# A change to a kernel

A Trainium2 kernel in raw Bass. Each change is traced through the code before it is run; then its result is given, and at the end why.

## The inputs

From the reference program:

~~~python
D_MODEL = 1024
BATCH = 1
SEQ = 256
DEPTH = 2
GRID_W = 64
CTX_LEN = 256
EPS = 1e-6
M_HEADS = 4
M_DH = D_MODEL // M_HEADS
M_WIDTH = M_HEADS * M_DH
M_CHUNK = 128
A_HEADS = 8
A_DH = D_MODEL // (2 * A_HEADS)
A_WIDTH = A_HEADS * 2 * A_DH
Q_BLOCK = 128
ROPE_BASE = 10000.0
H_WIDTH = D_MODEL
H_EMB = 33
H_FFN = 64
H_DECAY_MIN_PCT = 0.3
H_DECAY_MAX_PCT = 1.5
SHORT_CONV = 3
N_EXPERTS = 32
N_GROUPS = 4
TOPK_GROUPS = 1
TOP_K = 2
D_EXPERT = 512
MOE_BLOCK = 128
IN_SPLITS = (M_WIDTH, M_WIDTH, M_WIDTH, M_WIDTH, 4 * M_HEADS,
             A_WIDTH, A_WIDTH, A_WIDTH,
             H_WIDTH, H_WIDTH, H_WIDTH,
             3 * D_MODEL)
D_IN = sum(IN_SPLITS)
kernel_name = 'hybrid_mlstm_diffattn_hyena_moe_dit'
~~~

The reference program's inputs, by name, type and shape:

~~~text
x: float32 [1, 256, 1024]
c: float32 [1, 1024]
ctx: float32 [1, 256, 1024]
c_ctx: float32 [1024]
mod_w: float32 [2, 1024, 6144]
mod_b: float32 [2, 6144]
norm1_g: float32 [2, 1024]
norm2_g: float32 [2, 1024]
w_in: float32 [2, 1024, 13328]
merge_b: float32 [2, 3072]
m_conv_w: float32 [2, 3, 2048]
m_conv_b: float32 [2, 2048]
m_gate_b: float32 [2, 16]
m_norm_g: float32 [2, 256]
a_qnorm_g: float32 [2, 64]
a_knorm_g: float32 [2, 64]
a_lambda: float32 [2, 4, 64]
a_subln_g: float32 [2, 128]
h_conv_w: float32 [2, 3, 3072]
h_conv_b: float32 [2, 3072]
h_ffn_w1: float32 [2, 33, 64]
h_ffn_b1: float32 [2, 64]
h_ffn_w2: float32 [2, 64, 64]
h_ffn_b2: float32 [2, 64]
h_ffn_w3: float32 [2, 64, 2048]
h_freq: float32 [2, 64]
h_decay: float32 [2, 2048]
h_bias: float32 [2, 1024]
w_br_m: float32 [2, 1024, 1024]
w_br_a: float32 [2, 1024, 1024]
w_br_h: float32 [2, 1024, 1024]
w_out: float32 [2, 1024, 1024]
router_w: float32 [1024, 32]
router_b: float32 [32]
e_w1: float32 [2, 32, 1024, 512]
e_w3: float32 [2, 32, 1024, 512]
e_w2: float32 [2, 32, 512, 1024]
~~~

## The kernel

This version passes the check below. Parts that the changes do not touch are left out, as marked.

~~~python
import math
from contextlib import ExitStack, contextmanager
import numpy as np
import concourse.bass as bass
from concourse import mybir
P = 128
D = 1024
KC = D // P
SEQ = 256
NTOK = 2 * SEQ
DEPTH = 2
EPS = 1e-6
M_HEADS, M_DH = 4, 256
A_HEADS, A_DH = 8, 64
N_EXP, N_GRP, D_EXP, TOP_K = 32, 4, 512, 2
# ... lines 16 to 18 left out
SLOT = 128
# ... lines 20 to 23 left out
I32 = mybir.dt.int32
# ... lines 25 to 28 left out
AX = mybir.AxisListType
# ... lines 30 to 72 left out
class Chain:
    def __init__(self, eng, sem, base=0):
        self.eng, self.sem, self.base, self.n = eng, sem, base, 0
    def then(self, ins):
# ... lines 77 to 82 left out
        self.A = A
# ... lines 84 to 100 left out
        last = pe.matmul(out, lhs(k), rhs(k), start=(k == 0), stop=(k == n - 1))
# ... lines 102 to 109 left out
def split_accumulate(pe, out, lhs, rhs, n, before=None):
# ... lines 111 to 116 left out
        last = pe.matmul(out, l_hi, r_lo, start=False, stop=(k == n - 1))
# ... lines 118 to 125 left out
    at = {2: (132, 140), 1: (164, 172), 0: (178, 186)}[branch][s]
    return halves(K, at, at + 4, KC * P, KC)
def value_weights(K, branch, s):
    at = {2: (148, 156), 1: (180, 188), 0: (170, 160)}[branch][s]
    return halves(K, at, at + 4, KC * P, KC)
def part_ahead(K, branch, part):
    s, at = ((0, slice(P, 2 * P)), (1, slice(P, 2 * P)), (0, slice(0, P)))[part]
# ... lines 133 to 144 left out
    t0, ns = spans(l)
# ... lines 146 to 152 left out
        last = pe.matmul(out, w_hi[:, k, :], K.Hlo[:, k, t0:], start=False, stop=(k == KC - 1))
# ... lines 154 to 199 left out
    A = K.A
# ... lines 201 to 205 left out
def stage_norm_filter(nc, K, l):
    first = l == 0
# ... lines 208 to 210 left out
    with stage(nc, *names) as (consts_in, late_consts_in, ones_set, tanh_done, silu_done, modulated, rows_copied, mod_turned, mod_step, layer_done, sin_in, sin_done,
# ... lines 212 to 235 left out
        rows = K.f(166, 512)
        two_pi_lo = 2 * math.pi - two_pi_hi
        K.mix_ahead = following = Ahead(nc, f"hyena{l}")
# ... lines 239 to 258 left out
        def _(pe):
# ... lines 260 to 278 left out
            def spectra(q):
                cs, ft, half = spectrum(q)
# ... lines 281 to 332 left out
        def _(v):
# ... lines 334 to 389 left out
            v.tensor_tensor(sums[:, :, D:2 * D], taps[:, :, 0:D], taps[:, :, D:2 * D], ALU.subtract).then_inc(rn_step, 1)
            v.wait_ge(rooted, 2)
            for k in range(KC):
                v.tensor_tensor(raw[:, k, :], K.X[:, k, :], rstd, ALU.mult).then_inc(scaled, 1)
# ... lines 394 to 430 left out
            for q in range(6, 8):
                cs, ft, half = spectrum(q)
                rest(q)
                v.wait_ge(spectra_done, q + 1)
                v.tensor_copy(K.spec[:, cs, ft, half * 512:half * 512 + 512], spectrum_bank(q)).then_inc(last_copied, 1)
# ... lines 436 to 439 left out
        def _(act):
            def square():
                for k in range(KC):
                    act.activation(K.H[:, k, :], K.X[:, k, :], ACT.Square).then_inc(x_squared, 1)
# ... lines 444 to 460 left out
            def keep(q):
                cs, ft, half = spectrum(q)
                act.wait_ge(spectra_done, q + 1)
                act.activation(K.spec[:, cs, ft, half * 512:half * 512 + 512], spectrum_bank(q), ACT.Copy).then_inc(copied, 1)
# ... lines 465 to 482 left out
            if first:
                act.wait_ge(modulated, FIRST_TILES)
                act.activation(rows, K.ps[:, 6, :], ACT.Copy).then_inc(rows_copied, 1)
# ... lines 486 to 519 left out
def stage_hyena(nc, K, l):
    t0, ns = spans(l)
# ... lines 522 to 524 left out
    with stage(nc, *names) as (tile_in0, tile_in1, tile_used, projected, centred, convolved, z_ready, z_turned,
# ... lines 526 to 531 left out
        K.merge_ahead = ahead = Ahead(nc, f"merge{l}2")
# ... lines 533 to 549 left out
        back = K.ps[:, 6, 0:nt]
# ... lines 551 to 587 left out
        def _(pe):
            def project(u, s, j, before=None):
                pe.wait_ge(w_split, u * 3 + (j + 1))
                if before is not None:
                    pe.wait_ge(convolved, before * 3 + j + 1)
# ... lines 593 to 618 left out
            def step(u, s, first=False):
# ... lines 620 to 641 left out
        def _(act):
            act.sem_inc(descaled, 1)
            def weight(u, s, j, used=True):
# ... lines 645 to 648 left out
                elif s == 0 and j < 2:
                    act.sem_inc(w_rounded, 1)
# ... lines 651 to 658 left out
            def centre(u, s, j):
# ... lines 660 to 666 left out
                act.activation(out, projection(j, s), ACT.Identity, scale=K.cols[:, l, bass.ds(col, 1)],
                               bias=K.cols[:, l, bass.ds(u + (C_HCB + 8 * j), 1)]).then_inc(centred, 1)
# ... lines 669 to 673 left out
            def descale(u):
                act.wait_ge(synthesised, u + 1)
                act.wait_ge(unit_out, u + 2)
                act.activation(yc, back, ACT.Copy, scale=K.rn[:, bass.ds(u, 1)]).then_inc(descaled, 1)
            def step(u, s, first=False, weights=True):
# ... lines 679 to 702 left out
        def _(v):
            v.sem_inc(unit_out, 2)
# ... lines 705 to 707 left out
            for j in range(2):
                v.wait_ge(granules_ahead.split, j + 1)
                v.sem_inc(w_split, 1)
# ... lines 711 to 726 left out
            def mix(ch, u, s):
# ... lines 728 to 736 left out
                v.tensor_tensor(yr, yr, tmp, ALU.subtract).then_inc(mixed, 1)
# ... lines 738 to 752 left out
            def step(u, s, first=False, weights=True):
# ... lines 754 to 794 left out
def stage_merge(nc, K, l, branch, first):
    t0, ns = spans(l)
    nt = ns * SEQ
    order = {2: 0, 1: 1, 0: 2}[branch]
    with stage(nc, "tile_in0", "tile_in1", "cond_in", "cond_tanh", "cond_ready", "mod_in0", "mod_in1", "modulated", "mod_step", "first_rounded", "gate_split", "w_rounded", "w_split", "y_rounded", "y_split", "projected", "tanh_done", "gated",
# ... lines 800 to 805 left out
        K.mix_ahead = following = Ahead(nc, f"mix{l}{branch}")
# ... lines 807 to 816 left out
        bank = lambda s, j: gate_bank(branch, s) + j
# ... lines 818 to 853 left out
        def _(pe):
            pe.sem_inc(merged, 2)
# ... lines 856 to 868 left out
            pe.sem_inc(projected, 1)
# ... lines 870 to 890 left out
        def _(act):
# ... lines 892 to 905 left out
            def unit(u, s, more=True):
                act.wait_ge(projected, u * 2 + 1)
                act.wait_ge(merged, u + 1)
                act.activation(th[s], K.ps[:, bank(s, 0), 0:nt], ACT.Tanh, scale=0.5,
                               bias=K.half_mb[:, l, bass.ds(u + 8 * branch, 1)]).then_inc(tanh_done, 1)
# ... lines 911 to 938 left out
        def _(v):
# ... lines 940 to 945 left out
            if presplit:
                v.wait_ge(ahead.split, 3)
                v.sem_inc(w_split, 1)
# ... lines 949 to 969 left out
            def unit(u, s, more=True):
# ... lines 971 to 988 left out
                v.scalar_tensor_tensor(out=th[s], in0=th[s], scalar=1.0, in1=K.ps[:, bank(s, 1), 0:nt], op0=ALU.add,
                                       op1=ALU.mult).then_inc(gated, 1)
                if more:
                    weights(u + 2, s)
                v.wait_ge(gated, u + 1)
# ... lines 994 to 1019 left out
def stage_out(nc, K, l):
    t0, ns = spans(l)
    nt = ns * SEQ
    with stage(nc, "tile_in0", "tile_in1", "projected", "added", "squared", "summed", "w_rounded", "w_split", "y_rounded",
# ... lines 1024 to 1044 left out
        def _(pe):
            pe.sem_inc(added, 4 * ns)
# ... lines 1047 to 1061 left out
        def _(act):
            def weights(u):
                s = u % 2
                act.wait_ge(tile_in[s], u // 2 * 16 + 16)
                if u == 0:
                    act.sem_inc(w_rounded, 1)
# ... lines 1068 to 1076 left out
            for u in range(KC // 2):
                for c in range(2):
                    act.wait_ge(added, (u * 2 + c + 5) * ns)
                    act.activation(K.H[:, u * 2 + c, t0:], K.X[:, u * 2 + c, t0:], ACT.Square).then_inc(squared, 1)
# ... lines 1081 to 1084 left out
        def _(v):
            def weights(u):
                v.wait_ge(w_rounded, u + 1)
                if u == 0:
                    v.wait_ge(tile_ahead.split, 1)
                    v.sem_inc(w_split, 1)
# ... lines 1091 to 1110 left out
def stage_attention(nc, K, l):
    t0, ns = spans(l)
# ... lines 1113 to 1120 left out
    with stage(nc, *names) as (consts_in, tile_in0, tile_in1, lam_step, lam_sum, q_projected, k_projected, v_projected,
# ... lines 1122 to 1126 left out
        K.merge_ahead = ahead = Ahead(nc, f"merge{l}1")
# ... lines 1128 to 1161 left out
        def _(pe):
# ... lines 1163 to 1227 left out
            def step(u, s, first=False, more=True):
# ... lines 1229 to 1256 left out
            pe.sem_inc(v_projected, 1)
# ... lines 1258 to 1269 left out
        def _(act):
# ... lines 1271 to 1273 left out
            def weights(u, s, j, free):
# ... lines 1275 to 1278 left out
                if free is None and j < 2:
                    act.sem_inc(w_rounded, 1)
# ... lines 1281 to 1285 left out
            def values(u, s):
# ... lines 1287 to 1313 left out
            def step(u, s, first=False, more=True, then=True):
# ... lines 1315 to 1364 left out
        def _(v):
            v.tensor_tensor(prod, K.lam4[:, l, 0:4:2], K.lam4[:, l, 1:4:2], ALU.mult).then_inc(lam_step, 1)
            v.tensor_scalar(gsub, K.cols[:, l, C_SUB:C_SUB + 1], 1.0 - lam_init, None, ALU.mult).then_inc(lam_step, 1)
            for j in range(2):
                v.wait_ge(values_ahead.split, j + 1)
                v.sem_inc(w_split, 1)
# ... lines 1371 to 1373 left out
            v.tensor_tensor(lam[:, 2:3], lam[:, 1:2], lam[:, 0:1], ALU.subtract).then_inc(lam_step, 1)
# ... lines 1375 to 1442 left out
def stage_mlstm(nc, K, l):
    t0, ns = spans(l)
# ... lines 1445 to 1451 left out
    with stage(nc, *names) as (raw_in0, raw_in1, w_rounded, w_split, qk_projected, centred, tapped, tanhed, qk_ready, v_projected,
# ... lines 1453 to 1463 left out
        first = [t0, t0, 0, 0]
# ... lines 1465 to 1469 left out
        K.merge_ahead = ahead = Ahead(nc, f"merge{l}0")
# ... lines 1471 to 1473 left out
        B, A, M, E, zero = (a[0:36, :] for a in (B_all, A_all, M_all, E_all, zero_all))
# ... lines 1475 to 1609 left out
        def _(act):
            def weights_after(h, i):
# ... lines 1612 to 1615 left out
                if g == 0:
                    act.wait_ge(gates_ahead.split, 2)
                    act.sem_inc(w_rounded, 1)
                    return
                if g >= RING:
                    sem, n = ((qk_projected, h * 4 + i + 1) if i < 4 else (v_projected, h + 1) if i < 6 else
                              (o_projected, h * 2 + i - 5))
                    act.wait_ge(sem, n)
                round_off(act, W_hi[g % RING], raw[g % 4]).then_inc(w_rounded, 1)
            def prepare(h):
                def centre(j):
# ... lines 1627 to 1630 left out
                    act.activation(qk[j][:, j % 2, first[j]:], K.ps[:, j, first[j]:], ACT.Identity,
                                   scale=K.cols[:, l, bass.ds(col, 1)],
                                   bias=K.cols[:, l, bass.ds(h * 2 + (C_MCB + 8 * (j // 2) + j % 2), 1)]).then_inc(centred, 1)
# ... lines 1634 to 1647 left out
            def values(h):
# ... lines 1649 to 1718 left out
        def _(v):
            def weights_after(h, i):
# ... lines 1721 to 1723 left out
                if n == 0:
                    v.wait_ge(gates_ahead.split, 2)
                    v.sem_inc(w_split, 1)
# ... lines 1727 to 1729 left out
            def gate_scans():
# ... lines 1731 to 1738 left out
                v.tensor_tensor(low[0:36, :], low[64:100, :], mag[64:100, :], ALU.subtract).then_inc(scan_step, 1)
# ... lines 1740 to 1747 left out
                v.tensor_tensor(A, g[0:36, :], B, ALU.subtract).then_inc(scan_step, 1)
# ... lines 1749 to 1793 left out
            def weights(h):
# ... lines 1795 to 1804 left out
                def bound(n):
# ... lines 1806 to 1812 left out
                    else:
                        v.sem_inc(bounded, 1)
# ... lines 1815 to 1888 left out
def stage_moe(nc, K, l):
    t0, ns = spans(l)
    nt = ns * SEQ
    T = nt // P
    A = TOP_K * nt
    SC = A // P
    S = SLOT // 2
# ... lines 1896 to 1903 left out
    with stage(nc, *names) as (rooted, scaled, normed, v_normed, h_split, slots_ready, rows_made, rows_copied, diags, w_ready, pt_ready, y_rounded, y_split, consts_in, logits, logits_copied, logits_turned, exped, routed, counted, h_turned,
# ... lines 1905 to 1909 left out
        up_in = [[up_in0, up_in1], [up_in2, up_in3]]
        w2_in = [w2_in0, w2_in1]
# ... lines 1912 to 1918 left out
        ys = K.f(68, KC * (A + SLOT)).rearrange("p (k t) -> p k t", k=KC)
# ... lines 1920 to 1926 stand in the diff
            sp.dma_start(*expert_tiles(K, l, e, s)[2]).then_inc(w2_in[s], 16)
        def raise_half(pe, s, i, ks):
            w = (w1, w3)[i][s]
            for k in ks:
                for h in range(2):
                    last = pe.matmul(K.ps[h * S:h * S + S, 4 * s + i, 0:HF], xg[s][:, k, :], w[:, k, h * HF:h * HF + HF],
# ... lines 1933 to 1953 left out
        with nc.Block() as block:
# ... lines 1955 to 1970 left out
            cnt, cum, start, nb, cumb, ovr, le, zero32 = (K.f(late + 0.125 * i, 32) for i in range(8))
# ... lines 1972 to 1979 left out
            i8 = tiny(5, T * 8).bitcast(U32).rearrange("p (t n) -> p t n", n=8)
# ... lines 1981 to 1986 stand in the diff
                K.early.hand_over(sp, 0, up_in[0][0])
                sp.sem_inc(up_in[0][1], 16)
                K.early.hand_over(sp, 1, w2_in0)
                for i in range(3 - ns):
                    load_up(sp, 1, 1, i)
# ... lines 1992 to 1995 left out
            def _(pe):
# ... lines 1997 to 2020 left out
                for m, n in enumerate(early_turns):
                    turn(n)
                    if ns == 2 and m == 0:
                        pe.wait_ge(logits_copied, 1)
                        pe.transpose(K.ps[:, 3, P:2 * P], logit_rows, K.ident).then_inc(logits_turned, 1)
# ... lines 2026 to 2048 left out
                for n in range(n_first):
                    gather(n)
                    if n == 0:
# ... lines 2052 to 2059 stand in the diff
            @block.scalar
            def _(act):
# ... lines 2062 to 2093 left out
            def _(v):
                ch = Chain(v, chain)
                def do(ins):
                    ch.then(ins)
                    ch.wait()
                v.wait_ge(rooted, 2)
                for k in range(KC):
                    v.tensor_tensor(K.H[:, k, t0:], K.X[:, k, t0:], rstd, ALU.mult).then_inc(scaled, 1)
# ... lines 2102 to 2110 left out
                    remainder(v, h_lo[:, i, d], turn_bank(n), h_hi[:, i, d]).then_inc(h_split, 1)
                v.wait_ge(consts_in, 16)
# ... lines 2113 to 2118 stand in the diff
                v.wait_ge(exped, 1 if ns == 2 else T)
                do(v.tensor_scalar(s_, s_, 1.0, None, ALU.add))
                do(v.reciprocal(s_, s_))
                do(v.tensor_tensor(sbias, s_, rb.rearrange("p (a e) -> p a e", a=1).to_broadcast([P, T, 32]), ALU.add))
# ... lines 2123 to 2140 left out
                io = K.iota.rearrange("p (a e) -> p a e", a=1).to_broadcast([P, T, 32])
                for j, o in enumerate((first, second)):
                    ch.then(v.tensor_tensor(o, io, i2[:, :, j:j + 1].to_broadcast([P, T, 32]), ALU.is_equal))
                ch.wait()
                v.tensor_tensor(both, first, second, ALU.add).then_inc(routed, 1)
                for n in range(2, T):
# ... lines 2147 to 2154 stand in the diff
                    do(v.tensor_tensor(prod, o, destt, ALU.mult))
                    do(v.tensor_reduce(dest[:, :, j:j + 1], prod, AX.X, ALU.add))
                for c in range(A // 512):
                    at = slice(c * 512, c * 512 + 512)
                    for i in range(T):
                        do(v.tensor_scalar(oh[:, i, at], slot_iota[:, at], dest[:, i, 0:1], None, ALU.is_equal))
                        v.scalar_tensor_tensor(out=oh[:, i, at], in0=slot_iota[:, at], scalar=dest[:, i, 1:2], in1=oh[:, i, at].bitcast(F32),
                                               op0=ALU.is_equal, op1=ALU.add).then_inc(onehot, 1)
                    if c == 0:
                        for n in range(T, 2 * T):
                            rest(n)
# ... lines 2166 to 2174 stand in the diff
                do(v.tensor_scalar(le, K.iota, eb[:, 0:1], None, ALU.is_equal))
                do(v.tensor_tensor(le, le, ovr, ALU.mult))
                do(v.tensor_reduce(eb[:, 1:2], le, AX.X, ALU.add))
                do(v.tensor_scalar(eb[:, 2:3], K.pidx, -float(S), -float(S + A), ALU.mult, ALU.add))
# ... lines 2179 to 2186 stand in the diff
                    do(v.tensor_tensor(prod, o, s_, ALU.mult))
                    do(v.tensor_reduce(wsel[:, :, j:j + 1], prod, AX.X, ALU.add))
                do(v.tensor_tensor(wsum.rearrange("p (t a) -> p t a", a=1), wsel[:, :, 0:1], wsel[:, :, 1:2], ALU.add))
# ... lines 2190 to 2197 stand in the diff
        w_raw = [tiled(K.f(44 + 2 * j, nt)) for j in range(2)]
        rows = K.f(48, 4 * nt).rearrange("p (r t) -> p r t", r=4)
        junk = [K.f(56 + 4 * n, 2 * nt) for n in range(2)]
# ... lines 2201 to 2227 stand in the diff
                    with sp.If(n > b):
                        e = sp.value_load(ints[0:1, bass.ds(b + OVER_E, 1)], min_val=0, max_val=N_EXP - 1)
# ... lines 2230 to 2246 stand in the diff
                    out = K.ps[:, (2, 6, 2, 6)[r], 0:nt]
                    pe.wait_ge(diags, (2, 2, 8, 8)[r])
                    if r >= 2:
                        pe.wait_ge(rows_copied, r - 1)
                    for hi, lo in parts:
                        last = pe.matmul(out, K.ones_r, hi.rearrange("p t n -> p (t n)"), start=True, stop=lo is None)
# ... lines 2253 to 2289 stand in the diff
                        pe.wait_ge(o_taken, b + 1)
                        raise_half(pe, 0, 0, range(KC)).then_inc(o_half, 1)
# ... lines 2292 to 2297 left out
                        lower(pe, 0).then_inc(o_down, 1)
                        pe.wait_ge(o_out, b + 1)
# ... lines 2300 to 2306 stand in the diff
                def expert(e, s, with_rows=False):
                    act.wait_ge(half_up, e + 1)
                    act.activation(th[s], K.ps[:, 4 * s, 0:HF], ACT.Tanh, scale=0.5).then_inc(tanh_done, 1)
                    if with_rows:
                        for r in range(4):
                            act.wait_ge(rows_made, r + 1)
                            act.activation(rows[:, r, :], K.ps[:, (2, 6, 2, 6)[r], 0:nt], ACT.Copy).then_inc(rows_copied, 1)
                    act.wait_ge(g_turned, e + 1)
# ... lines 2315 to 2325 stand in the diff
                        act.wait_ge(o_step, b + 1)
# ... lines 2327 to 2329 left out
                        act.wait_ge(o_down, b + 2)
# ... lines 2331 to 2341 stand in the diff
                    r = v.value_load(ints[0:1, bass.ds(e + START, 1)], min_val=0, max_val=A)
                    v.tensor_copy(xg[s], xs[:, :, bass.ds(r, S)]).then_inc(taken, 1)
                def store(e, s):
                    r = v.value_load(ints[0:1, bass.ds(e + START, 1)], min_val=0, max_val=A)
                    v.wait_ge(y_back, e + 1)
# ... lines 2347 to 2353 stand in the diff
                                                               cols.to_broadcast([P, T, P]), ALU.mult)
                    for j in range(2):
                        spread(d_dest[j], dest[:, :, j:j + 1]).then_inc(diags, 1)
                    for j in range(2):
                        spread(w_raw[j], wsel[:, :, j:j + 1]).then_inc(diags, 1)
                        spread(w_hi[j], wsel[:, :, j:j + 1]).then_inc(diags, 1)
                    v.wait_ge(diags, 6)
                    for j in range(2):
                        remainder(v, w_lo[j], w_raw[j], w_hi[j]).then_inc(diags, 1)
                def weigh(cs):
                    v.wait_ge(slots_ready, SC)
                    v.wait_ge(rows_copied, 4)
                    for c in cs:
                        if c >= 2:
                            v.wait_ge(w_ready, c - 1)
# ... lines 2369 to 2375 stand in the diff
                    if beside:
                        weigh(beside)
                    v.wait_ge(up, e + 1)
# ... lines 2379 to 2412 stand in the diff
                v.sem_inc(o_back, 1)
                with v.Fori(0, n_over) as b:
                    with v.If(n > b):
                        r = v.value_load(ints[0:1, bass.ds(b + OVER_S, 1)], min_val=0, max_val=A)
                        v.wait_ge(o_up, b + 1)
                        v.tensor_copy(xg[0], xs[:, :, bass.ds(r, S)]).then_inc(o_taken, 1)
# ... lines 2419 to 2424 left out
                                               op1=ALU.mult).then_inc(o_gated, 1)
# ... lines 2426 to 2433 stand in the diff
            banks = 6
# ... lines 2435 to 2440 left out
            def _(v):
                def place(c):
                    v.tensor_scalar(pt[:, c, :], rows[:, 0, :], slot_of[:, c:c + 1], None, ALU.is_equal).then_inc(combine_step, 1)
                    v.wait_ge(combine_step, c + 1)
                    v.scalar_tensor_tensor(out=pt[:, c, :], in0=rows[:, 1, :], scalar=slot_of[:, c:c + 1], in1=pt[:, c, :].bitcast(F32),
                                           op0=ALU.is_equal, op1=ALU.add).then_inc(pt_ready, 1)
                for c in range(SC):
                    place(c)
                    for n in (2 * c, 2 * c + 1):
                        at = slice(n % 2 * 512, n % 2 * 512 + 512)
                        v.wait_ge(y_rounded, n + 1)
                        v.scalar_tensor_tensor(out=y_lo[:, c, at], in0=K.ps[:, n % 2, :], scalar=w_slot[:, c:c + 1], in1=y_hi[:, c, at].bitcast(F32),
                                               op0=ALU.mult, op1=ALU.subtract).then_inc(y_split, 1)
# ... lines 2454 to 2489 left out
            def _(act):
                for n in range(2 * SC):
                    act.wait_ge(y_turned, n + 1)
                    act.wait_ge(w_ready, SC)
                    act.activation(y_hi[:, n // 2, n % 2 * 512:n % 2 * 512 + 512], K.ps[:, n % 2, :], ACT.Copy,
                                   scale=w_slot[:, n // 2:n // 2 + 1]).then_inc(y_rounded, 1)
def stage_result(nc, K):
    with stage(nc, "result_out") as (result_out,), nc.Block() as block:
        @block.sync
        def _(sp):
            sp.dma_start(K.A["outT"], K.X[:, :, SEQ:]).then_inc(result_out, 16)
            sp.wait_ge(result_out, 16)
            clear_left(sp)
def build(nc, A):
    K = Core(A)
    LEFT.clear()
    with ExitStack() as ctx:
        sb = lambda n, s, d=F32: ctx.enter_context(nc.sbuf_tensor(n, s, d))
# ... lines 2508 to 2518 left out
        K.f, K.r = place, rounded_at
        K.i = lambda kib, n: place(kib, n).bitcast(I32)
        K.ring = lambda s, n=3072: place(64 + 12 * s, n)
        chunked = lambda kib: K.f(kib, KC * NTOK).rearrange("p (k t) -> p k t", k=KC)
        K.X, K.H, K.Y, K.YB = chunked(0), chunked(16), chunked(32), chunked(48)
        K.dft = K.f(172, 4 * 2 * SEQ).rearrange("p (c t n) -> p c t n", c=4, t=2)
        K.spec = K.f(180, 2 * 2 * D).rearrange("p (c f n) -> p c f n", c=2, f=2)
        K.neg_m = K.f(132, 8 * NTOK).rearrange("p (r t) -> p r t", r=8)
        K.gate_cols = K.f(148, 2 * 4 * 36).rearrange("p (j t r) -> p j t r", j=2, t=4)
        K.masks = K.f(150, 2 * 2 * SEQ).rearrange("p (d b t) -> p d b t", d=2, b=2)
        K.hs = K.f(154, 4 * D).rearrange("p (t h c) -> p t h c", t=4, h=M_HEADS)
        K.og = K.YB
        K.Hhi, K.Hlo = (K.r(kib, KC * NTOK).rearrange("p (k t) -> p k t", k=KC) for kib in (16, 88))
        ident = sb("ident", [P, P]); K.ident = ident[:, :]
# ... lines 2533 to 2536 left out
        before = sb("before", [P, P]); K.before = before[:, :]
        iota = sb("iota", [P, 32]); K.iota = iota[:, :]
        cols = sb("cols", [P, DEPTH * N_COLS]); K.cols = cols[:, :].rearrange("p (l n) -> p l n", l=DEPTH)
        mod = sb("mod", [P, DEPTH * 48 * 2]); K.mod = mod[:, :].rearrange("p (j s) -> p j s", s=2)
        gain = sb("gain", [P, DEPTH * 2 * KC * 2]); K.gain = gain[:, :].rearrange("p (l h k s) -> p l h k s", l=DEPTH, h=2, s=2)
        hmb = sb("half_mb", [P, DEPTH * 24]); K.half_mb = hmb[:, :].rearrange("p (l n) -> p l n", l=DEPTH)
        rn = sb("rn", [P, KC]); K.rn = rn[:, :]
        modb = sb("modb", [P, DEPTH * 48]); K.modb = modb[:, :]
# ... lines 2545 to 2551 stand in the diff
        K.early = Early(nc, 4)
        K.first = Transfers(nc, "first_in", 12)
# ... lines 2554 to 2565 left out
def tables():
# ... lines 2567 to 2587 left out
    out["iota"] = np.tile(np.arange(32, dtype=f), (P, 1))
# ... lines 2589 to 2603 left out
def lay_out(inp):
    g = {k: np.asarray(v) for k, v in inp.items()}
    f = np.float32
    A = {"d_" + k: v for k, v in tables().items()}
# ... lines 2608 to 2654 left out
    beside = lambda at, n=P: slab([pick(at, n)])
# ... lines 2656 to 2662 left out
        A[name] = g[name].reshape(DEPTH, N_EXP, chunks, P, -1).transpose(0, 1, 3, 2, 4).reshape(DEPTH, N_EXP, P, -1)
# ... lines 2664 to 2677 left out
~~~

## The check

Each version is built for the chip and then run in the instruction-level simulator with its race detector on. The run must end, and the outputs must be finite and agree with the reference within bounds. A version can fail by a data race, a semaphore race, a deadlock, NaN or inf, wrong values, a read of memory that it has not written, or a refusal by the build. The simulator fills memory that was never written with NaN and refuses most reads of bytes that still belong to an earlier tile.

## Change 1, to the kernel above

~~~diff
--- before.py
+++ after.py
@@ -1920,7 +1920,10 @@
         dest = K.route[:, 0:2 * T].rearrange("p (t j) -> p t j", j=2)
         wsel = K.route[:, 8:8 + 2 * T].rearrange("p (t j) -> p t j", j=2)
         ints = K.ints
-        START, OVER_E, OVER_S, OVER_N = 0, 32, 48, 64
+        START, EXPERT, OVER_E, OVER_S, OVER_N = 0, 40, 80, 96, 112
+        EXTRAS = 6 if ns == 2 else 0
+        FIRST_BLOCKS, LAST_BLOCKS = N_EXP - 4 + EXTRAS, 4
+        BLOCKS = FIRST_BLOCKS + LAST_BLOCKS
         def load_up(sp, e, s, i):
             sp.dma_start(*expert_tiles(K, l, e, s)[i]).then_inc(up_in[s][i], 16)
         def load_down(sp, e, s):
@@ -1981,6 +1984,11 @@
             i2 = tiny(7, T * 2).rearrange("p (t n) -> p t n", n=2)
             wsum = tiny(8, T)
             eb = tiny(9, 8)
+            apart = lambda i, n: K.f((101 if l == 0 else 62) + 0.125 * i, n)
+            movable, over, over_upto, chosen, at_block, step = (apart(i, 32) for i in range(6))
+            in_order, upto, from_ = (apart(6 + 2 * i, 64) for i in range(3))
+            behind = [apart(12 + 0.25 * i, EXTRAS) for i in range(2)]
+            passed, zero64 = apart(13, 32 * EXTRAS).rearrange("p (e i) -> p e i", i=max(EXTRAS, 1)), apart(19, 64)
             @block.sync
             def _(sp):
                 K.early.hand_over(sp, 3, consts_in)
@@ -2052,8 +2060,8 @@
                         for m in late_turns:
                             turn(m)
                 pe.wait_ge(starts_ready, 1)
-                for j in range(2):
-                    last = pe.transpose(K.ps[0:1, 0, 128 + j * P:256 + j * P], eb[:, j:j + 1], K.ident)
+                for m, j in enumerate((0, 1, 4, 5) if EXTRAS else (0, 1)):
+                    last = pe.transpose(K.ps[0:1, 0, m * P:m * P + P], eb[:, j:j + 1], K.ident)
                 last.then_inc(starts_turned, 1)
                 for n in range(n_first, KC * A // 512):
                     gather(n)
@@ -2113,6 +2121,11 @@
                 rank = K.iota[:, 28:32]
                 do(v.tensor_scalar(g4b, rank.rearrange("p (a e) -> p a e", a=1).to_broadcast([P, T, 4]), -1.0, 32.0, ALU.mult, ALU.add))
                 do(v.memset(zero32, 0.0))
+                if EXTRAS:
+                    do(v.memset(zero64, 0.0))
+                    do(v.tensor_scalar(movable, K.iota, 1.5, None, ALU.is_gt))
+                    for i, (each, plus) in enumerate(((3.0, 5.0), (4.0, 6.0))):
+                        do(v.tensor_scalar(behind[i], K.iota[:, 0:EXTRAS], each, plus, ALU.mult, ALU.add))
                 do(v.memset(both_and_none[:, T, :], 0.0))
                 for n in range(2):
                     rest(n)
@@ -2147,8 +2160,20 @@
                     rest(n)
                 v.wait_ge(counted, 1)
                 do(v.tensor_copy(cnt, counts[:, T * 32:T * 32 + 32]))
-                do(v.tensor_tensor_scan(cum, cnt, zero32, 0.0, ALU.add, ALU.add))
-                do(v.tensor_tensor(start, cum, cnt, ALU.subtract))
+                if EXTRAS:
+                    do(v.scalar_tensor_tensor(out=over, in0=cnt, scalar=float(S), in1=movable, op0=ALU.is_gt, op1=ALU.mult))
+                    do(v.tensor_tensor_scan(over_upto, over, zero32, 0.0, ALU.add, ALU.add))
+                    do(v.scalar_tensor_tensor(out=chosen, in0=over_upto, scalar=float(EXTRAS), in1=over, op0=ALU.is_le, op1=ALU.mult))
+                    do(v.tensor_tensor(in_order[:, 0:32], cnt, chosen, ALU.mult))
+                    do(v.tensor_tensor(in_order[:, 32:64], cnt, in_order[:, 0:32], ALU.subtract))
+                    do(v.tensor_tensor_scan(upto, in_order, zero64, 0.0, ALU.add, ALU.add))
+                    do(v.tensor_tensor(from_, upto, in_order, ALU.subtract))
+                    do(v.tensor_tensor(step, from_[:, 0:32], from_[:, 32:64], ALU.subtract))
+                    do(v.tensor_tensor(step, step, chosen, ALU.mult))
+                    do(v.tensor_tensor(start, step, from_[:, 32:64], ALU.add))
+                else:
+                    do(v.tensor_tensor_scan(cum, cnt, zero32, 0.0, ALU.add, ALU.add))
+                    do(v.tensor_tensor(start, cum, cnt, ALU.subtract))
                 do(v.tensor_tensor(destt, counts[:, 0:T * 32].rearrange("p (t e) -> p t e", e=32),
                                    start.rearrange("p (a e) -> p a e", a=1).to_broadcast([P, T, 32]), ALU.add))
                 for j, o in enumerate((first, second)):
@@ -2166,9 +2191,14 @@
                 do(v.tensor_scalar(nb, cnt, float(S), None, ALU.is_gt))
                 for j in range(1, -(-(nt - S) // S)):
                     do(v.scalar_tensor_tensor(out=nb, in0=cnt, scalar=float(S + S * j), in1=nb, op0=ALU.is_gt, op1=ALU.add))
+                if EXTRAS:
+                    do(v.tensor_tensor(cum, start, cnt, ALU.add))
+                    do(v.tensor_tensor(nb, nb, chosen, ALU.subtract))
                 do(v.tensor_tensor_scan(cumb, nb, zero32, 0.0, ALU.add, ALU.add))
                 do(v.tensor_tensor(ovr, cumb, nb, ALU.subtract))
                 do(v.scalar_tensor_tensor(out=ovr, in0=ovr, scalar=float(S), in1=cum, op0=ALU.mult, op1=ALU.add))
+                if EXTRAS:
+                    do(v.scalar_tensor_tensor(out=ovr, in0=chosen, scalar=-float(S), in1=ovr, op0=ALU.mult, op1=ALU.add))
                 do(v.tensor_scalar(le, cumb, K.pidx, None, ALU.is_le))
                 do(v.tensor_reduce(eb[:, 0:1], le, AX.X, ALU.add))
                 do(v.tensor_scalar(eb[:, 0:1], eb[:, 0:1], float(N_EXP - 1), None, ALU.min))
@@ -2179,8 +2209,38 @@
                 do(v.tensor_tensor(eb[:, 1:2], eb[:, 1:2], eb[:, 2:3], ALU.add))
                 do(v.tensor_tensor(eb[:, 3:4], cumb[:, N_EXP - 1:N_EXP], K.pidx, ALU.is_gt))
                 do(v.tensor_tensor(eb[:, 1:2], eb[:, 1:2], eb[:, 3:4], ALU.mult))
-                v.tensor_scalar(eb[:, 1:2], eb[:, 1:2], float(A), None, ALU.add).then_inc(starts_ready, 1)
-                do(v.tensor_copy(ints[:, START:START + 32], start[0:1, :]))
+                do(v.tensor_scalar(eb[:, 1:2], eb[:, 1:2], float(A), None, ALU.add))
+                def sum_where(out, mask, values):
+                    do(v.tensor_tensor(step, mask, values, ALU.mult))
+                    do(v.tensor_reduce(out, step, AX.X, ALU.add))
+                def count_passed(out, values, marks):
+                    do(v.tensor_tensor(passed, values.rearrange("p (e a) -> p e a", a=1).to_broadcast([P, 32, EXTRAS]),
+                                       marks.rearrange("p (a i) -> p a i", a=1).to_broadcast([P, 32, EXTRAS]), ALU.is_ge))
+                    do(v.tensor_reduce(out, passed, AX.X, ALU.add))
+                if EXTRAS:
+                    do(v.tensor_scalar(over, chosen, -1.0, 1.0, ALU.mult, ALU.add))
+                    do(v.tensor_tensor_scan(at_block, over, zero32, 0.0, ALU.add, ALU.add))
+                    do(v.tensor_tensor(at_block, at_block, over, ALU.subtract))
+                    count_passed(step, at_block, behind[0])
+                    do(v.scalar_tensor_tensor(out=at_block, in0=step, scalar=over_upto[:, N_EXP - 1:N_EXP], in1=at_block, op0=ALU.min, op1=ALU.add))
+                    count_passed(step, at_block, behind[1])
+                    do(v.tensor_tensor(at_block, at_block, step, ALU.add))
+                    do(v.scalar_tensor_tensor(out=step, in0=over_upto, scalar=5.0, in1=at_block, op0=ALU.mult, op1=ALU.subtract))
+                    do(v.tensor_tensor(step, step, chosen, ALU.mult))
+                    do(v.tensor_tensor(at_block, at_block, step, ALU.add))
+                    do(v.tensor_scalar(le, at_block, K.pidx, None, ALU.is_equal))
+                    sum_where(eb[:, 4:5], le, K.iota)
+                    do(v.tensor_scalar(ovr, start, -float(A), None, ALU.add))
+                    sum_where(eb[:, 5:6], le, ovr)
+                    do(v.tensor_scalar(over, at_block, 1.0, None, ALU.add))
+                    do(v.scalar_tensor_tensor(out=le, in0=over, scalar=K.pidx, in1=chosen, op0=ALU.is_equal, op1=ALU.mult))
+                    do(v.tensor_scalar(ovr, cum, -float(S + A), None, ALU.add))
+                    sum_where(eb[:, 6:7], le, ovr)
+                    do(v.tensor_tensor(eb[:, 5:6], eb[:, 5:6], eb[:, 6:7], ALU.add))
+                    do(v.tensor_scalar(eb[:, 5:6], eb[:, 5:6], float(A), None, ALU.add))
+                else:
+                    do(v.tensor_copy(ints[:, START:START + 32], start[0:1, :]))
+                v.sem_inc(starts_ready, 1)
                 do(v.tensor_copy(ints[:, OVER_N:OVER_N + 1], cumb[0:1, N_EXP - 1:N_EXP]))
                 do(v.memset(xs[:, :, A:], 0.0))
                 for j, o in enumerate((first, second)):
@@ -2190,8 +2250,11 @@
                 do(v.reciprocal(wsum, wsum))
                 do(v.tensor_tensor(wsel, wsel, wsum.rearrange("p (t a) -> p t a", a=1).to_broadcast([P, T, 2]), ALU.mult))
                 v.wait_ge(starts_turned, 1)
-                do(v.tensor_copy(ints[:, OVER_E:OVER_E + 16], K.ps[0:1, 0, P:P + 16]))
-                do(v.tensor_copy(ints[:, OVER_S:OVER_S + 16], K.ps[0:1, 0, 2 * P:2 * P + 16]))
+                do(v.tensor_copy(ints[:, OVER_E:OVER_E + 16], K.ps[0:1, 0, 0:16]))
+                do(v.tensor_copy(ints[:, OVER_S:OVER_S + 16], K.ps[0:1, 0, P:P + 16]))
+                if EXTRAS:
+                    do(v.tensor_copy(ints[:, EXPERT:EXPERT + BLOCKS], K.ps[0:1, 0, 2 * P:2 * P + BLOCKS]))
+                    do(v.tensor_copy(ints[:, START:START + BLOCKS], K.ps[0:1, 0, 3 * P:3 * P + BLOCKS]))
                 v.wait_ge(onehot, T * A // 512)
         tiled = lambda a: a.rearrange("p (t n) -> p t n", t=T)
         d_dest, w_hi, w_lo = ([tiled(K.r(kib + 2 * j, nt)) for j in range(2)] for kib in (32, 36, 40))
@@ -2201,27 +2264,40 @@
         slot_of, w_slot = (K.f(64 + 0.25 * n, SC) for n in range(2))
         with nc.Block() as block:
             number = lambda eng: eng.value_load(ints[0:1, OVER_N:OVER_N + 1], min_val=0, max_val=n_over)
-            MID = N_EXP // 2
+            step = 5 if EXTRAS else 4
+            GROUPS = (N_EXP - 8) // 4
             @block.sync
             def _(sp):
-                def body(e, s, freed=None):
+                def refill(p, s, k, block, freed=None):
+                    e = sp.value_load(ints[0:1, bass.ds(block + EXPERT, 1)], min_val=0, max_val=N_EXP - 1) if EXTRAS else p + 2
                     for i, sem in enumerate((half_up, up, down_done)):
-                        sp.wait_ge(sem, e + 1)
+                        sp.wait_ge(sem, k + 1)
                         if freed is not None:
                             sp.wait_ge((o_half, o_up, o_down)[i], freed)
                         if i < 2:
-                            load_up(sp, e + 2, s, i)
+                            load_up(sp, e, s, i)
                         else:
-                            load_down(sp, e + 2, s)
+                            load_down(sp, e, s)
                 if ns == 2:
                     load_up(sp, 1, 1, 1)
                     load_down(sp, 1, 1)
-                with sp.Fori(0, MID // 2 - 1) as i:
-                    for s in range(2):
-                        body(i * 2 + s, s)
+                def group(p, k, half):
+                    if half == 0:
+                        refill(p, 0, k, k + step - 2)
+                        refill(p + 1, 1, k + step - 3, k + step - 1)
+                    else:
+                        refill(p + 2, 0, k + step - 2, k + step)
+                        refill(p + 3, 1, k + step - 1, k + step + 1)
+                for p in range(4):
+                    refill(p, p % 2, p, p + 2)
+                with sp.Fori(0, GROUPS - 1) as i:
+                    for half in range(2):
+                        group(i * 4 + 4, i * step + 4, half)
+                last_group = (4 * GROUPS, (GROUPS - 1) * step + 4)
+                group(*last_group, 0)
                 n = number(sp)
                 for sem in (half_up, up, down_done):
-                    sp.wait_ge(sem, MID - 1)
+                    sp.wait_ge(sem, FIRST_BLOCKS - 1)
                 for sem in (o_half, o_up, o_down):
                     sp.sem_inc(sem, 1)
                 with sp.Fori(0, n_over) as b:
@@ -2230,17 +2306,16 @@
                         for (dst, src), used, landed in zip(expert_tiles(K, l, e, 0), (o_half, o_up, o_down), (o_in1, o_in3, o_in2)):
                             sp.wait_ge(used, b + 1)
                             sp.dma_start(dst, src).then_inc(landed, 16)
-                body(MID - 2, 0, n + 1)
-                body(MID - 1, 1)
-                with sp.Fori(0, MID // 2 - 1) as i:
-                    for s in range(2):
-                        body(i * 2 + (MID + s), s)
+                refill(N_EXP - 6, 0, FIRST_BLOCKS - 2, FIRST_BLOCKS, n + 1)
+                refill(N_EXP - 5, 1, FIRST_BLOCKS - 1, FIRST_BLOCKS + 1)
+                for m in range(2):
+                    refill(N_EXP - 4 + m, m, FIRST_BLOCKS + m, FIRST_BLOCKS + m + 2)
             @block.tensor
             def _(pe):
                 pe.sem_inc(stored, 2)
-                def back(e, s):
+                def back(e, s, again=False):
                     pe.wait_ge(y_out, e + 1)
-                    pe.wait_ge(stored, e + 1)
+                    pe.wait_ge(stored, e + (2 if again else 1))
                     turn_back(pe, s).then_inc(y_back, 1)
                 def row(r):
                     parts = [(hi, None) for hi in (d_dest[r],)] if r < 2 else [(w_hi[r - 2], w_lo[r - 2])]
@@ -2253,37 +2328,46 @@
                         if lo is not None:
                             last = pe.matmul(out, K.ones_r, lo.rearrange("p t n -> p (t n)"), start=False, stop=True)
                     last.then_inc(rows_made, 1)
-                def expert(e, s, first=False, rows=False):
-                    pe.wait_ge(taken, e + 1)
+                def expert(k, s, p=None, first=False, rows=False):
+                    pe.wait_ge(taken, k + (1 if p is not None else 2))
                     for i in range(2):
-                        pe.wait_ge(up_in[s][i], (e - s) * 8 + 16)
+                        if p is not None:
+                            pe.wait_ge(up_in[s][i], (p - s) * 8 + 16)
                         raise_half(pe, s, i, range(KC)).then_inc((half_up, up)[i], 1)
                         if rows:
-                            pe.wait_ge(y_out, e)
+                            pe.wait_ge(y_out, k)
                             for r in (2 * i, 2 * i + 1):
                                 row(r)
                     if rows:
                         pe.wait_ge(rows_copied, 4)
                     if not first:
-                        back(e - 1, 1 - s)
-                    pe.wait_ge(gated, e + 1)
+                        back(k - 1, s if p is None else 1 - s)
+                    pe.wait_ge(gated, k + 1)
                     turn_gated(pe, s).then_inc(g_turned, 1)
-                    pe.wait_ge(g_copied, e + 1)
-                    pe.wait_ge(w2_in[s], (e - s) * 8 + 16)
+                    pe.wait_ge(g_copied, k + 1)
+                    if p is not None:
+                        pe.wait_ge(w2_in[s], (p - s) * 8 + 16)
                     lower(pe, s).then_inc(down_done, 1)
-                def half_of_experts(at, rows=False):
-                    expert(at, 0, first=True)
-                    expert(at + 1, 1)
-                    with pe.Fori(0, MID // 2 - (2 if rows else 1)) as i:
-                        for s in range(2):
-                            expert(i * 2 + (at + 2 + s), s)
-                    if rows:
-                        expert(at + MID - 2, 0, rows=True)
-                        expert(at + MID - 1, 1)
-                    back(at + MID - 1, 1)
-                half_of_experts(0)
+                def first_blocks():
+                    expert(0, 0, 0, first=True)
+                    for k in range(1, 4):
+                        expert(k, k % 2, k)
+                    with pe.Fori(0, GROUPS) as i:
+                        k, p = i * step + 4, i * 4 + 4
+                        expert(k, 0, p)
+                        expert(k + 1, 1, p + 1)
+                        if EXTRAS:
+                            expert(k + 2, 1)
+                        expert(k + step - 2, 0, p + 2)
+                        expert(k + step - 1, 1, p + 3)
+                    back(FIRST_BLOCKS - 1, 1)
+                def last_blocks():
+                    for m in range(LAST_BLOCKS):
+                        expert(FIRST_BLOCKS + m, m % 2, N_EXP - LAST_BLOCKS + m, first=m == 0, rows=m == 2)
+                    back(BLOCKS - 1, 1)
+                first_blocks()
                 n = number(pe)
-                pe.wait_ge(stored, MID + 1)
+                pe.wait_ge(stored, FIRST_BLOCKS + 1)
                 with pe.Fori(0, n_over) as b:
                     with pe.If(n > b):
                         pe.wait_ge(o_in1, b * 16 + 16)
@@ -2300,7 +2384,7 @@
                         pe.wait_ge(o_stored, b + 1)
                         turn_back(pe, 0).then_inc(o_back, 1)
                 pe.wait_ge(o_stored, n + 1)
-                half_of_experts(MID, rows=True)
+                last_blocks()
             @block.scalar
             def _(act):
                 act.preload_act_table(ACT.Exp)
@@ -2315,11 +2399,13 @@
                     act.activation(gT[s], gated_turned(s), ACT.Copy).then_inc(g_copied, 1)
                     act.wait_ge(down_done, e + 1)
                     act.activation(y[s], K.ps[:, 4 * s + 2, :], ACT.Copy).then_inc(y_out, 1)
-                with act.Fori(0, MID // 2) as i:
-                    for s in range(2):
-                        expert(i * 2 + s, s)
+                for k in range(4):
+                    expert(k, k % 2)
+                with act.Fori(0, GROUPS) as i:
+                    for j, s in enumerate((0, 1, 1, 0, 1) if EXTRAS else (0, 1, 0, 1)):
+                        expert(i * step + (4 + j), s)
                 n = number(act)
-                act.wait_ge(y_back, MID)
+                act.wait_ge(y_back, FIRST_BLOCKS)
                 with act.Fori(0, n_over) as b:
                     with act.If(n > b):
                         act.wait_ge(o_half, b + 2)
@@ -2331,11 +2417,8 @@
                         act.wait_ge(o_back, b + 1)
                         act.activation(y[0], K.ps[:, 2, :], ACT.Copy).then_inc(o_out, 1)
                 act.wait_ge(o_back, n + 1)
-                with act.Fori(0, MID // 2 - 1) as i:
-                    for s in range(2):
-                        expert(i * 2 + (MID + s), s)
-                expert(N_EXP - 2, 0, with_rows=True)
-                expert(N_EXP - 1, 1)
+                for m in range(LAST_BLOCKS):
+                    expert(FIRST_BLOCKS + m, m % 2, with_rows=m == 2)
             @block.vector
             def _(v):
                 def take(e, s):
@@ -2347,7 +2430,7 @@
                     v.wait_ge(stored, e + 2)
                     keep(v, s, r).then_inc(stored, 1)
                 def diagonals():
-                    v.wait_ge(taken, N_EXP)
+                    v.wait_ge(taken, BLOCKS)
                     for c in range(SC):
                         v.tensor_scalar(slot_of[:, c:c + 1], K.pidx, float(c * P), None, ALU.add).then_inc(slots_ready, 1)
                     spread = lambda out, cols: v.tensor_tensor(out, K.ident.rearrange("p (a n) -> p a n", a=1).to_broadcast([P, T, P]),
@@ -2369,7 +2452,7 @@
                         v.scalar_tensor_tensor(out=junk[c % 2], in0=rows[:, 0:2, :].rearrange("p r t -> p (r t)"), scalar=slot_of[:, c:c + 1],
                                                in1=rows[:, 2:4, :].rearrange("p r t -> p (r t)"), op0=ALU.is_equal, op1=ALU.mult,
                                                accum_out=w_slot[:, c:c + 1]).then_inc(w_ready, 1)
-                def expert(e, s, first=False, then=True, beside=()):
+                def expert(e, s, then=None, before=None, beside=()):
                     v.wait_ge(tanh_done, e + 1)
                     v.scalar_tensor_tensor(out=part, in0=th[s], scalar=1.0, in1=K.ps[:, 4 * s, 0:HF], op0=ALU.add,
                                            op1=ALU.mult).then_inc(gate_step, 1)
@@ -2379,34 +2462,45 @@
                     v.wait_ge(gate_step, e + 1)
                     v.scalar_tensor_tensor(out=g, in0=part, scalar=0.5, in1=K.ps[:, 4 * s + 1, 0:HF], op0=ALU.mult,
                                            op1=ALU.mult).then_inc(gated, 1)
-                    if not first:
-                        store(e - 1, 1 - s)
-                    if then:
-                        take(e + 2, s)
+                    if before is not None:
+                        store(e - 1, before)
+                    if then is not None:
+                        take(then, s)
                     v.wait_ge(g_turned, e + 1)
-                def half_of_experts(at, extra=None):
-                    take(at, 0)
-                    take(at + 1, 1)
-                    if extra is not None:
-                        v.wait_ge(o_stored, extra + 1)
-                    expert(at, 0, first=True)
-                    expert(at + 1, 1)
-                    with v.Fori(0, MID // 2 - 2) as i:
-                        for s in range(2):
-                            expert(i * 2 + (at + 2 + s), s)
-                    if extra is None:
-                        expert(at + MID - 2, 0, then=False)
-                        expert(at + MID - 1, 1, then=False)
-                    else:
-                        diagonals()
-                        expert(at + MID - 2, 0, then=False)
-                        weigh(range(SC * 5 // 8))
-                        expert(at + MID - 1, 1, then=False, beside=range(SC * 5 // 8, SC * 7 // 8))
-                        weigh(range(SC * 7 // 8, SC))
-                        v.wait_ge(w_ready, SC)
-                    store(at + MID - 1, 1)
-                half_of_experts(0)
-                v.wait_ge(stored, MID + 2)
+                def first_blocks():
+                    for k in range(2):
+                        take(k, k)
+                    for k in range(4):
+                        expert(k, k % 2, k + 2, 1 - k % 2 if k else None)
+                    def group(k, last):
+                        expert(k, 0, k + step - 2, 1)
+                        if EXTRAS:
+                            expert(k + 1, 1, k + 2, 0)
+                            expert(k + 2, 1, k + 4, 1)
+                        else:
+                            expert(k + 1, 1, k + 3, 0)
+                        expert(k + step - 2, 0, None if last else k + step, 1)
+                        expert(k + step - 1, 1, None if last else k + step + 1, 0)
+                    with v.Fori(0, GROUPS - 1) as i:
+                        group(i * step + 4, False)
+                    group((GROUPS - 1) * step + 4, True)
+                    store(FIRST_BLOCKS - 1, 1)
+                def last_blocks(extra):
+                    at = FIRST_BLOCKS
+                    for m in range(2):
+                        take(at + m, m)
+                    v.wait_ge(o_stored, extra + 1)
+                    expert(at, 0, at + 2)
+                    expert(at + 1, 1, at + 3, 0)
+                    diagonals()
+                    expert(at + 2, 0, None, 1)
+                    weigh(range(SC * 5 // 8))
+                    expert(at + 3, 1, None, 0, beside=range(SC * 5 // 8, SC * 7 // 8))
+                    weigh(range(SC * 7 // 8, SC))
+                    v.wait_ge(w_ready, SC)
+                    store(at + 3, 1)
+                first_blocks()
+                v.wait_ge(stored, FIRST_BLOCKS + 2)
                 n = number(v)
                 v.sem_inc(o_step, 1)
                 v.sem_inc(o_stored, 1)
@@ -2426,8 +2520,8 @@
                         v.wait_ge(o_back, b + 2)
                         v.wait_ge(o_stored, b + 1)
                         keep(v, 0, r).then_inc(o_stored, 1)
-                half_of_experts(MID, n)
-                v.wait_ge(stored, N_EXP + 2)
+                last_blocks(n)
+                v.wait_ge(stored, BLOCKS + 2)
         with nc.Block() as block:
             y_hi, y_lo = (K.r(kib, SC * D).rearrange("p (c d) -> p c d", c=SC) for kib in (104, 136))
             pt = K.r(32, SC * nt).rearrange("p (c t) -> p c t", c=SC)
@@ -2545,7 +2639,7 @@
         eps = sb("eps", [P, 1]); K.eps = eps[:, :]
         pidx = sb("pidx", [P, 1]); K.pidx = pidx[:, :]
         route = sb("route", [P, 16]); K.route = route[:, :]
-        ints = sb("ints", [1, 96], I32); K.ints = ints[:, :]
+        ints = sb("ints", [1, 128], I32); K.ints = ints[:, :]
         lam4 = sb("lam4", [A_DH, DEPTH * 4]); K.lam4 = lam4[:, :].rearrange("p (l n) -> p l n", l=DEPTH)
         ps = ctx.enter_context(nc.psum_tensor("ps", [P, 8, 512], F32))
         K.ps = ps[:, :, :]
~~~

### Trace

1. The hunks, in order.
 - Constants: `ints` offsets START 0, EXPERT 40, OVER_E 80, OVER_S 96, OVER_N 112; EXTRAS 6 or 0; FIRST_BLOCKS, BLOCKS.
 - Scratch `apart` at 101 or 62 KiB.
 - PE: four starts transposes, into bank 0 columns `m * P`.
 - Vector: new constants, the choice of experts, new `start`, `nb` and `ovr` corrections, `at_block`, `eb[:, 4:7]`; `starts_ready` now from `sem_inc`; copies into `ints`.
 - Expert block: sp `refill`/`group`; PE `back(..., again=False)`, `expert(k, s, p)`; scalar block order; vector `expert(e, s, then, before)`; counts changed to FIRST_BLOCKS and BLOCKS.
 - `ints` grows from 96 to 128.

2. Sizes. With ns = 2, FIRST_BLOCKS = 28 + 6 = 34 and BLOCKS = 38; GROUPS = 6, and 4 + 6·5 = 34. With ns = 1: 28, 32, and 4 + 6·4 = 28. START takes 0..37, EXPERT 40..77, OVER_E 80..95, OVER_S 96..111, OVER_N 112, all below 128.

3. Scratch. Six 32-float rows fill units 0..5 of 128 bytes; the three 64-float rows take 6..11; `behind` is 24 bytes at 12 and 12.25; `passed` is 768 bytes, 13..18; `zero64` takes 19..20. The end is 2.625 KiB past the base, with no self-overlap. At 101 KiB it lies inside `ys` (68 to 104 KiB at A = 1024), whose printed stores come in the next Block. Other users of those bytes in this Block are in omitted lines.

4. Is each scratch read preceded by a write? `movable`, `behind` and `zero64` are set under `if EXTRAS`; `over`, `over_upto`, `chosen`, `in_order`, `upto`, `from_` and `step` are written in use order; `cum` is written by `start + cnt` before `ovr`. Each goes through `do`, which waits on the chain. The following `v.sem_inc(starts_ready, 1)` is a sequencer action, but the preceding `do` has waited for completion, so `eb` is complete.

5. Is the schedule arithmetic right? Extra i follows primary 5+4i. `behind[0]` = 5+3i shifts unchosen experts, capped by the total; `behind[1]` = 6+4i adds the extra blocks. Chosen number c gets 5c: c = 1 gives block 5, with its extra at 6; c = 2 gives 10 and 11. With six chosen, the last unchosen index 25 becomes primary 31 and block 37. An empty extra block gets start A, the zeroed pad.

6. Are rows clobbered? The extra starts at `cum - S`, inside its expert's rows since cnt > 64, and `nb` and `ovr` each give up one end-aligned block. Unchosen blocks spill into later unchosen experts, which are stored later, or past A into the pad. Values hold.

7. Weights on sp. `refill(p + 1, 1, k + step - 3, k + step - 1)`: for k = 4, slot 1 is last read by block 6, so half_up ≥ 7 is awaited, then primary 7 is loaded for block 8. The PE awaits `(p - s) * 8 + 16`: 64 for p = 7, the fourth load. The last group (p 24, k 29) runs half 0; after overflow, refills follow blocks 32, 33, 34, 35. This closes.

8. Takes on vector, group k = 4. Order: take 7 (slot 0), take 6 (slot 1), take 8, take 9, take 10. Counts before the group are 6 (blocks 0..5), so take 7 makes 7, take 6 makes 8, take 8 makes 9. The PE's extra awaits `k + 2` = 8 for block 6, which is take 6; block 7 also awaits 8. Each take follows `v.wait_ge(up, e + 1)` of the block that last read that `xg` slot. This closes.

9. Do the repeated slot's other buffers collide? Blocks 5 and 6 both use slot 1. Raising block 6 overwrites gate banks read for block 5; the PE awaited gated ≥ 6 in block 5. `th[1]` is rewritten by the scalar engine after g_turned ≥ 6, which follows gated. `y[1]` for block 6 is written after down_done ≥ 7, behind the turn-back of block 5 on the PE. `lower` for block 6 follows y_out ≥ 6, awaited by the turn-back of block 5. All closed.

10. Does the turn-back bank collide? `back` awaits `pe.wait_ge(stored, e + (2 if again else 1))`, then `turn_back(pe, s).then_inc(y_back, 1)`. `stored` starts at 2, so e+1 means blocks 0..e-2 are stored: right for alternating slots. For two blocks in a row in one slot, block e-1 must also be stored, that is e+2, which is what `again` supplies.

11. The callers are `back(k - 1, s if p is None else 1 - s)`, `back(FIRST_BLOCKS - 1, 1)` and `back(BLOCKS - 1, 1)`. None passes `again`. Run it at the first extra: PE block 6 calls back(5, 1); the prior slot-1 user is block 3, stored ≥ 6 covers 0..3, fine. PE block 7 (p = 6) calls back(6, 1); the prior user is block 5, which needs stored ≥ 8. The wait is stored ≥ 7, covering only 0..4.

12. Does another wait order store(5)? On vector, store(5, 1) stands in `expert(6, 1, 8, 1)`, after gated count 7 and before take 8 (taken = 9). PE block 7 awaits taken ≥ 8, reached by take 6 in vector's expert 5, before store(5). y_out ≥ 7 comes through down_done 7, g_copied 7, g_turned 7 and gated 7, all needing only the gated instruction ahead of store(5). The up_in waits come from half_up and up. `gated` for block 7 is awaited after `back`. No edge covers `keep` of block 5.

13. So `turn_back` of block 6 may write the slot-1 PSUM area while `keep(v, 1, r)` still reads block 5 from it. The bodies are omitted, but both take the slot, and the stored wait exists for that reuse. The Trainium skill's PSUM page says a TensorE write and a VectorE read of one bank and quadrant are not arbitrated: an error is raised and reads go wrong. The same gap recurs in all six groups (blocks 11, 16, ..., 31) at ns = 2.

14. Remaining places. back(33, 1) follows block 32 in slot 0 and is fine. `diagonals` awaits taken ≥ 38, matching 34 + 4 takes. The bank 0 columns widen to 0..511; earlier users are in omitted lines.

15. Weighing: the routing, loads, takes and counts close. The unordered pair of steps 11 to 13 exists on every schedule of layer 0, though timing may often hide it from the values; a race detector looks for the missing order itself. The forecast is a data race in PSUM between the PE's turn-back of an extra block and vector's store of the block before it.

Verdict before the run: it fails with a data race (chance of passing: 7 in 100).

### Result

The version failed with a data race.

~~~text
PsumBankConflict: PSUM bank conflict (core 0): PE WRITE(ps) and the earlier DVE READ(ps) both use PSUM bank 7, partitions 0-31, and nothing orders them: the earlier instruction is DVE instruction #1237 and engine PE is only synchronized with DVE instructions through #1236.
Prior Instruction I-10272 : DVE TensorCopy out=[dt.float32@low_arena_set:R[DVE_tmp_10277][[26624, 128], [1152, 4], [4608, 2], [1, 64]]] in=[dt.float32@ps_set+3584:[[4096, 128], [1, 512]]]  update:S[stored_1]++1
Current Instruction I-9423 :  PE Matmult wait:S[stored_1]>=R[PE_tmp_9366] out=[dt.float32@ps_set+3584:[[4096, 128], [1, 128]]] in=[dt.float32@ident_set:[[128, 128], [1, 128]], dt.float32@low_arena_set+7168:[[26624, 128], [1, 128]]] start_tensor_calc=True stop_tensor_calc=True is_transpose=True tile_size=(128, 128) tile_position=(0, 0) 
~~~

## Trying a fix

Steps 11 to 13 found this: PE's turn-back into bank 7 waits on `stored` one count short of DVE's read, instruction #1237, with PE synchronized only through #1236. The `back` issued by the block after an extra must pass `again`; the other slots alternate.

~~~diff
--- before.py
+++ after.py
@@ -2329,5 +2329,5 @@
                             last = pe.matmul(out, K.ones_r, lo.rearrange("p t n -> p (t n)"), start=False, stop=True)
                     last.then_inc(rows_made, 1)
-                def expert(k, s, p=None, first=False, rows=False):
+                def expert(k, s, p=None, first=False, rows=False, again=False):
                     pe.wait_ge(taken, k + (1 if p is not None else 2))
                     for i in range(2):
@@ -2342,5 +2342,5 @@
                         pe.wait_ge(rows_copied, 4)
                     if not first:
-                        back(k - 1, s if p is None else 1 - s)
+                        back(k - 1, s if p is None else 1 - s, again)
                     pe.wait_ge(gated, k + 1)
                     turn_gated(pe, s).then_inc(g_turned, 1)
@@ -2359,5 +2359,5 @@
                         if EXTRAS:
                             expert(k + 2, 1)
-                        expert(k + step - 2, 0, p + 2)
+                        expert(k + step - 2, 0, p + 2, again=EXTRAS > 0)
                         expert(k + step - 1, 1, p + 3)
                     back(FIRST_BLOCKS - 1, 1)
~~~

Block 7 now awaits `stored` at 8, which counts store(5, 1). Vector issues that store after the gated instruction of block 6 and needs only `y_back` at 6, already supplied by PE block 6, so no cycle arises. The same holds in all six groups. Remaining risks are the left-out bodies, since the first run stopped before reaching them. Chance of passing: 87 in 100.

The patched version passed the check.

The run confirms the cure, though not on a chip. Block 6's turn-back can no longer overlap block 5's `keep`, an overlap never allowed; no other printed place needs it. In the forecast, "needs only `y_back` at 6" is false: `store` also awaits `v.wait_ge(stored, e + 2)`, 7, already supplied by `store(4)`. Nor were all left-out bodies unreached: the message shows a turn-back and `keep`'s copy running.

## Why change 1 failed

`stored` starts at 2, so e+1 guarantees stores through block e-2. That suffices only when the slot's previous block is e-2 or earlier. Before the change, strict alternation over two slots ensured this; the change's extra block makes it e-1, which needs e+2. The Trainium skill's PSUM page says that overlapping accesses would harm a chip: an error is raised and readers mostly get wrong data.

The trace in hindsight. Steps 10 to 12 decided it, and they hold. Step 13 left the bank open because `turn_back` and `keep` are left out; the message settles it. Step 3's other users of the scratch and step 14's earlier users of bank 0 rest on left-out lines. The patched version changes neither place and passed, so the check found no fault in either. No second fault showed.

To carry over. When a change puts two consecutive blocks in the same slot of a two-slot pipeline, recount each slot-reuse wait for that pair. When a stronger wait sits behind a default argument, check that every caller that needs it passes it.
